# A change to a kernel

A Trainium2 kernel in raw Bass. Each change is traced through the code before it is run; then its result is given, and at the end why.

## The inputs

From the reference program:

~~~python
D_MODEL = 1024
BATCH = 1
SEQ = 256
DEPTH = 2
N_MIXERS = 2
CONV_WIDTH = 3
ATTN_GROUPS = ((128, 1), (512, 4), (2048, 16))
N_GROUPS = len(ATTN_GROUPS)
HEADS_PER_GROUP = 5
HEAD_DIM = 64
ATTN_WIDTH = N_GROUPS * HEADS_PER_GROUP * HEAD_DIM
ROPE_THETA = 10000.0
D_FF = 2816
N_EXPERTS = 8
TOP_K = 2
D_FF_EXPERT = 2816
RMS_EPS = 1e-6
N_EVEN = (DEPTH + 1) // 2
N_ODD = DEPTH // 2
GRID_W = 64
NA_HEADS = 4
SW_HEADS = 6
SW_KV_HEADS = 2
AX_HEADS = 6
AX_KV_HEADS = 2
MIX_WIDTH = (NA_HEADS + SW_HEADS + AX_HEADS) * HEAD_DIM
NA_WIN_ROWS = 8
NA_WIN_COLS = 16
SW_RADIUS = 128
BLOCK = 128
T5_BUCKETS = 32
T5_MAX_DIST = 128
FFN_HIDDEN = ((8 * D_MODEL + 3 * 256 - 1) // (3 * 256)) * 256
IN_SPLITS = (NA_HEADS * HEAD_DIM, NA_HEADS * HEAD_DIM, NA_HEADS * HEAD_DIM,
             SW_HEADS * HEAD_DIM, SW_KV_HEADS * HEAD_DIM, SW_KV_HEADS * HEAD_DIM,
             AX_HEADS * HEAD_DIM, AX_KV_HEADS * HEAD_DIM, AX_KV_HEADS * HEAD_DIM)
IN_WIDTH = sum(IN_SPLITS)
def setup_inputs(seed=0):
    out = dict(first_inputs(seed))
    for name, value in second_inputs(seed + 1).items():
        if name != "x":
            out[name + "_2"] = value
    return out
def setup_inputs(seed=0):
    import zlib
    import numpy as np
    out = dict(_drawn_inputs(seed))
    spreads = {}
    factors = {'g_attn_2': 8.0,
     'rpb_na_2': 5.952,
     'sink_sw_2': 8.0,
     't5_table_2': 7.857,
     'gq_ax_2': 8.0,
     'gk_ax_2': 8.0,
     'g_group_2': 8.0,
     'g_ffn_2': 8.0,
     'g_final_2': 5.45}
    for name, (base, spread) in spreads.items():
        noise = np.random.default_rng([zlib.crc32(name.encode()), seed]).standard_normal(out[name].shape)
        drawn = base * np.exp(spread * noise) if base else spread * noise
        out[name] = __import__('jax').numpy.asarray(drawn.astype(out[name].dtype))
    for name, factor in factors.items():
        out[name] = (out[name] * factor).astype(out[name].dtype)
    return out
~~~

## The kernel

This version passes the check below. Parts that the changes do not touch are left out, as marked.

~~~python
import math
from contextlib import ExitStack
import concourse.bass as bass
import numpy as np
from concourse import mybir
F32 = mybir.dt.float32
F32R = mybir.dt.float32r
I32 = mybir.dt.int32
U32 = mybir.dt.uint32
ALU = mybir.AluOpType
ACT = mybir.ActivationFunctionType
AXX = mybir.AxisListType.X
P = 128
S = 256
T = S // P
D = 1024
# ... lines 17 to 22 left out
HD = 64
# ... lines 24 to 26 left out
HG = 5
W1 = H1 * HD
QKV1 = 3 * W1
QKV2 = 2048
H2 = 16
SW = 128
GW = 64
KH = 4
REL = 2 * S - 1
UNIT = 1024
R = 11
# ... lines 38 to 42 left out
FFN_UNITS = STEPS * STEP_UNITS
# ... lines 44 to 48 left out
N_QKV1 = N_FFN0 + FFN_UNITS
N_WO1 = N_QKV1 + 24
N_MOE = N_WO1 + W1 // KR
assert N_MOE % R == 0 and N_MOE % H == 0 and FFN_UNITS % R == 0 and FFN_UNITS % H == 0
N_IN2, N_WO2, N_FFN2 = 0, 16, 24
LAYER_UNITS = N_FFN2 + FFN_UNITS
# ... lines 55 to 61 stand in the diff
        if j < STEPS:
            order += [("gu", j, u) for u in range(4)]
# ... lines 64 to 74 left out
MOD_ORDER = mod_order()
MOD_IN_CONV = MOD_GATE + MOD_COLS
MOD_FFN_FROM, MOD_FFN_OVER, MOD_SP_LATER = AHEAD + 2, 52, 2
# ... lines 78 to 83 stand in the diff
ROWS_NORMED = 20
# ... lines 85 to 91 stand in the diff
def constants():
    c = np.zeros((P, C_W), np.float32)
# ... lines 94 to 106 left out
    masks = [(k <= q) & (q - k <= 128), (k <= q) & ((q - k) % 4 == 0), (k <= q) & ((q - k) % 16 == 0)]
# ... lines 108 to 125 left out
def build(nc, g, out, ctx):
    def sb(name, shape, dt=F32):
        return ctx.enter_context(nc.sbuf_tensor(name, shape, dt))
    def sem(name):
        return ctx.enter_context(nc.semaphore(name))
# ... lines 131 to 146 left out
    raw = landing.enter_context(nc.sbuf_tensor("raw_units", [P, R, UNIT], F32))
# ... lines 148 to 163 left out
    qkv = mx("qkv", [P, T * QKV1])
    qkT = mx("qkT", [P, 16, S])
# ... lines 166 to 171 stand in the diff
    vecs = qkv[:, 700:700 + P]
    rope_ang = qkv[:, 900:900 + 4 * 32].rearrange("p (a t f) -> p a t f", a=2, t=T)
    rope_k = qkv[:, 1100:1100 + T * 32].rearrange("p (t f) -> p t f", t=T)
# ... lines 175 to 178 left out
    macc = ex("moe_sum", [P, T, D])
# ... lines 180 to 194 left out
    ps = ctx.enter_context(nc.psum_tensor("ps", [P, 8, 512], F32))
# ... lines 196 to 199 left out
    class Flow:
        def __init__(self, k):
            self.raw_in = [sem(f"raw_in{k}_{i}") for i in range(R)]
            self.hi = sem(f"unit_high{k}")
            self.lo = sem(f"unit_split{k}")
            self.used = sem(f"unit_used{k}")
# ... lines 206 to 210 left out
    fa, fb = Flow("A"), Flow("B")
# ... lines 212 to 222 left out
    s_mused, s_mred, s_gred = sem("mod_unit_used"), sem("mod_cols_in_psum"), sem("mod_gate_in_psum")
# ... lines 224 to 226 left out
    s_xn, s_htp, s_hth, s_htl = sem("xn_ready"), sem("hT_in_psum"), sem("hT_high_done"), sem("hT_split")
    s_part, s_res = sem("proj_part_in_psum"), sem("residual_rows_added")
    s_sq, s_rstd, s_xna = sem("squares_summed"), sem("rstd_ready"), sem("xn_scalar_half")
    s_haf = sem("hT_whole_out")
# ... lines 231 to 242 stand in the diff
    s_fg = sem("final_gain_in")
    s_now = sem("rank_gate_copied")
    s_rw, s_rwh, s_rws = sem("router_in_s"), sem("router_high_s"), sem("router_split_s")
    s_hb, s_hbe = sem("h_back_in_psum"), sem("h_tokens_ready")
# ... lines 247 to 252 left out
    s_yh, s_yl, s_scat, s_macc = sem("y_high_done"), sem("y_split"), sem("scattered"), sem("moe_added")
# ... lines 254 to 262 left out
    def issue_unit(eng, f, n0, k, it, src, rows=P, moe_end=0):
        n = n0 + k
        base = n - R + 1
        if f is fb and base <= 0:
            eng.wait_ge(fa.used, moe_end + base)
        elif not (isinstance(it, int) and base <= 0):
            eng.wait_ge(f.used, base + FFN_UNITS * it)
        slot = raw[:rows, n % R, :]
        for dst, s in src(slot):
            eng.dma_start(dst, s).then_inc(f.raw_in[n % R], 16)
# ... lines 273 to 289 left out
    for _ in range(2):
        loads_b += [1] * N_FFN2 + [2 if key[0] == "gu" else 1 for key in ORDER]
    in_b, _ = slot_table(loads_b)
# ... lines 293 to 299 left out
    def split_high(eng, f, n, it=0, rows=P, width=UNIT):
        sm, v = arrived(f, n, it)
        eng.wait_ge(sm, v)
        if not isinstance(it, int) or n >= H:
            eng.wait_ge(f.used, n - H + 1 + FFN_UNITS * it)
        eng.activation(whi[:rows, n % H, 0:width], raw[:rows, n % R, 0:width], ACT.Copy).then_inc(f.hi, 1)
    def split_low(eng, f, n, it=0, rows=P, width=UNIT):
        eng.wait_ge(f.hi, n + 1 + FFN_UNITS * it)
        eng.tensor_tensor(low[:rows, n % R, 0:width], raw[:rows, n % R, 0:width],
                          whi[:rows, n % H, 0:width].bitcast(F32), ALU.subtract).then_inc(f.lo, 1)
    def product(pe, dst, ah, al, bh, bl, start, stop, **kw):
        pe.matmul(dst, ah, bh, start=start, stop=False, **kw)
        pe.matmul(dst, ah, bl, start=False, stop=False, **kw)
        return pe.matmul(dst, al, bh, start=False, stop=stop, **kw)
    def ffn_source(wg, wu, wd):
        gv, uv = kp(wg), kp(wu)
        def src(k):
            kind, j, u = ORDER[k]
            if kind == "gu":
                def put(slot):
                    v = slot.rearrange("p (a b n) -> p a b n", a=2, b=2)
                    return [(v[:, :, 0, :], gv[:, 2 * u:2 * u + 2, j * FW:(j + 1) * FW]),
                            (v[:, :, 1, :], uv[:, 2 * u:2 * u + 2, j * FW:(j + 1) * FW])]
            else:
                def put(slot):
                    r0 = (j * FK + u) * P
# ... lines 326 to 331 stand in the diff
        else:
# ... lines 333 to 346 left out
    MAIN_COLS, MAIN_GATE = (0, 1, 2, 4, 5, 6, 7), (0, 1, 3, 4, 5, 6, 7)
# ... lines 348 to 353 left out
    def gu_bank(j, tiles):
# ... lines 355 to 360 stand in the diff
        sp.dma_start(table[:, :], g["c_table"]).then_inc(s_table, 16)
        mod_at = [0]
        def mods(n):
            for q in range(mod_at[0], mod_at[0] + n):
                m, _, k, third = MOD_ORDER[q]
                w = mod_source(m)[0]
                if q >= MOD_SLOTS:
                    sp.wait_ge(s_mused, q - MOD_SLOTS + 1)
                sp.dma_start(mod_in[:, q % MOD_SLOTS, :], w[k * P:(k + 1) * P, third * MOD_W:(third + 1) * MOD_W])\
                    .then_inc(s_min[q % MOD_SLOTS], 16)
            mod_at[0] += n
        def phase(f, n0, count, src, it=0, rows=P, between=0, moe_end=0, later=0, first=0):
            for k in range(first, count):
                issue_unit(sp, f, n0, k, it, src(k), rows, moe_end)
                mods(spread(between, MOD_FFN_OVER if count == FFN_UNITS else count, k - later))
        def blocks(w, width):
            s = blocks_source(w, width)
            return lambda k: simple(*s(k))
        def rows_of(w, rows=P):
            v = w.rearrange("(k p) n -> p k n", p=rows)
            return lambda k: (lambda slot: [(slot[:, :], v[:, k, :])])
        sp.dma_start(x[:, :, :], g["x"].rearrange("b (t p) d -> p (b t) d", p=P)).then_inc(s_x, 16)
# ... lines 383 to 400 stand in the diff
            if k >= SP_LATER:
                mods(CONV_MODS[k - SP_LATER + AHEAD] if k - SP_LATER + AHEAD < 24 else 1 if k < 29 else 0)
        phase(fa, N_FFN0, FFN_UNITS, ffn_source(g["ffn_w_gate"][0], g["ffn_w_up"][0], g["ffn_w_down"][0]),
              between=2 * (MOD_GATE + MOD_COLS), later=MOD_FFN_FROM + MOD_SP_LATER)
        phase(fa, N_QKV1, 24, blocks(g["attn_w_qkv"][0], 480))
        phase(fa, N_WO1, W1 // KR, rows_of(g["attn_w_o"][0], KR), rows=KR)
        mods(MOD_GATE + MOD_COLS)
        sp.wait_ge(s_pv, H1)
        sp.dma_start(final_gain[:, :], g["final_g"].partition_broadcast(P)).then_inc(s_fg, 16)
# ... lines 410 to 417 left out
        sp.wait_ge(s_flag, 1)
        more = sp.value_load(flag[0:1, 0:1], min_val=0, max_val=1)
        with sp.If(more > 0):
            with sp.Fori(E, 2 * E) as it:
                experts_pass(it, it - E)
        with sp.Else():
            sp.nop()
        for l in range(2):
            n0 = l * LAYER_UNITS
# ... lines 427 to 445 stand in the diff
            phase(fb, n0 + N_FFN2, FFN_UNITS, ffn2, first=3,
                  between=MOD_GATE + (MOD_COLS if l == 0 else 0), later=MOD_FFN_FROM + MOD_SP_LATER)
        sp.wait_ge(s_mused, len(MOD_ORDER))
        sp.dma_start(mod_in[:, 0, :], g["g_final_2"].partition_broadcast(P)).then_inc(s_fg, 16)
        for t in range(T):
            sp.wait_ge(s_fin, t + 1)
            sp.dma_start(out.rearrange("b (t p) d -> p (b t) d", p=P)[:, t, :], x[:, t, :]).then_inc(s_store, 16)
        sp.wait_ge(s_store, 16 * T)
    @block.gpsimd
    def _(pool):
# ... lines 456 to 464 left out
        for i, (at, n, src) in enumerate(rows):
            pool.dma_start(vecs[at:at + n, :], src).then_inc(s_vec[i], 16)
# ... lines 467 to 473 stand in the diff
        def zero_gate(m):
            i = MAIN_GATE.index(m)
# ... lines 476 to 494 left out
        for m in range(3, 8):
            zero_gate(m)
            if m < 7:
# ... lines 498 to 504 stand in the diff
        if not second:
# ... lines 506 to 527 left out
    def _(pe):
# ... lines 529 to 536 left out
        pe.matmul(ps[0:6, 6, 0:REL], qkT[0:33, 0, 0:6], qkv[0:33, 0:REL], start=True, stop=True).then_inc(s_bz, 1)
        def sum_cols(m):
# ... lines 539 to 545 left out
            last.then_inc(s_mred, 1)
# ... lines 547 to 569 left out
        def conv_in():
            for n in range(24):
                nb, kpair = n // 4, n % 4
                pe.wait_ge(fa.lo, N_CONV_IN + n + 1)
                if nb == 0:
                    pe.wait_ge(s_htl, HT(0) + 2 * kpair + 2)
# ... lines 576 to 579 left out
                for ci in range(4):
                    bank = 2 * (nb % 2) + ci // 2
                    dst = ps[:, bank, (ci % 2) * S:(ci % 2 + 1) * S]
# ... lines 583 to 588 left out
                last.then_inc(fa.used, 1)
        def project_out(f, n0, chunks, rows, ready, conv=False):
# ... lines 591 to 599 left out
            for k in range(chunks):
                pe.wait_ge(f.lo, n0 + k + 1)
                pe.wait_ge(*ready(k))
                if k < chunks - 2:
# ... lines 604 to 608 left out
                    last.then_inc(f.used, 1)
                if conv and k == 2:
                    sum_gate(0)
            for t in range(T):
                for half in range(2):
                    if (t, half) != (T - 1, 1):
                        unit(chunks - 2, t, half)
                        unit(chunks - 1, t, half).then_inc(s_part, 1)
# ... lines 617 to 627 stand in the diff
                    for t in range(T):
                        for kk in range(2):
                            k = 2 * kpair + kk
                            if b == 0 and t == 0:
                                pe.wait_ge(s_htl, HT(s) + k + 1)
                            last = product(pe, ps[:, 2 * (b % 2) + t, 0:width],
                                           hTh[:, k, t * P:(t + 1) * P], hTl[:, k, t * P:(t + 1) * P],
                                           whi[:, n % H, kk * width:(kk + 1) * width],
                                           low[:, n % R, kk * width:(kk + 1) * width],
                                           start=k == 0, stop=k == DC - 1)
                    last.then_inc(f.used, 1)
                    if (b, kpair) in beside:
                        beside[b, kpair]()
        def qk_transposes(a, first, end):
            second = a > 0
            for nth in range(first, end):
# ... lines 644 to 647 left out
                for i in range(2):
                    c = 2 * pair + i
                    for t in range(T):
                        at = i * S + t * P
                        dst = ps[:, 4 + nth % 4, at:at + P]
                        if not second:
                            base = (c % 8) * P + (W1 if c >= 8 else 0)
                            w = P if c % 8 < 7 else HD
                            src = qkv[:, t * QKV1 + base:t * QKV1 + base + w]
                            last = pe.transpose(dst[0:w], src, ident)
                        else:
                            if c < 12:
                                base = c * P if c < 4 else 768 + (c - 4) * P if c < 8 else 1408 + (c - 8) * P
                                src = qkv[:, t * QKV2 + base:t * QKV2 + base + P]
                            else:
                                at2 = 2 * QKV2 + ((c - 12) * T + t) * P
                                src = qkv[:, at2:at2 + P]
                            last = pe.transpose(dst, src, ident)
                last.then_inc(s_qtp, 1)
        def attention(a):
            second = a > 0
# ... lines 669 to 671 left out
            width = QKV2 if second else QKV1
            pairs = (n + 1) // 2
            pair = lambda p: range(2 * p, min(2 * p + 2, n)) if 0 <= p < pairs else ()
            for p in range(pairs + 2):
                if p and p < pairs:
                    pe.wait_ge(s_max, i0 + 2 * p)
                for qt in range(T):
                    for i in pair(p):
                        qc, qh, kc, kh, _ = heads[order[i]]
# ... lines 681 to 696 left out
                for j in pair(p - 2):
# ... lines 698 to 700 left out
                    for qt in range(T):
                        dst = ps[:, 2 * qt + h // 8, (h % 8) * HD:(h % 8 + 1) * HD]
# ... lines 703 to 721 left out
        def swiglu(f, n0, step0, tiles, it=0, first=(), hooks=None, gate=None):
            units, steps = FFN_UNITS * it, STEPS * it
            for j in range(STEPS + 2):
                if j < STEPS:
# ... lines 726 to 732 stand in the diff
                        pe.wait_ge(f.lo, n + 1 + units)
                        for t in range(tiles):
                            for kk in range(2):
                                if j == 0 and t == 0 and hooks is None:
                                    pe.wait_ge(s_htl, first_ht + 2 * u + kk + 1)
                                k = 2 * u + kk
                                last = product(pe, ps[:, gu_bank(j, tiles) + t, :],
# ... lines 740 to 743 left out
                        last.then_inc(f.used, 1)
# ... lines 745 to 760 left out
                if j >= 2:
# ... lines 762 to 771 left out
                    for kk in range(FK):
                        pe.wait_ge(f.lo, n0 + POS["down", i, kk] + 1 + units)
                        if i < STEPS - 1 or tiles == 1:
# ... lines 775 to 777 left out
                            last.then_inc(f.used, 1)
                    if i == STEPS - 1 and tiles == T:
                        for t in range(T):
                            for half in range(2):
# ... lines 782 to 784 left out
                                else:
                                    unit(0, t, half).then_inc(f.used, 1)
                                    unit(1, t, half).then_inc(f.used, 1)
# ... lines 788 to 794 left out
        pe.wait_ge(s_htl, HT(1))
# ... lines 796 to 799 left out
        swiglu(fa, N_FFN0, 0, T, gate=1)
        normed_T(2)
        def queries():
# ... lines 803 to 805 left out
        def keys():
            pe.wait_ge(s_q, 2)
            qk_transposes(0, 4, 8)
# ... lines 809 to 815 stand in the diff
        y_transposes(0)
        project_out(fa, N_WO1, W1 // KR, KR, lambda k: (s_yTl, k + 1))
# ... lines 818 to 820 left out
        for c in range(DC):
            pe.wait_ge(s_htl, HT(3) + c + 1)
# ... lines 823 to 825 left out
        def back(t, c0, c1):
            for c in range(c0, c1):
                last = pe.transpose(ps[:, 4 + 2 * t + c // 4, (c % 4) * P:(c % 4 + 1) * P],
                                    hf[:, c, t * P:(t + 1) * P], ident)
            return last
        back(0, 0, 4)
        pe.wait_ge(s_lge, 1)
        for t in range(T):
            last = pe.matmul(ps[:, 1, t * E:(t + 1) * E], act[0:2 * E, 0, t * P:(t + 1) * P],
# ... lines 835 to 847 stand in the diff
            pe.wait_ge(s_hot, value)
# ... lines 849 to 855 left out
        def scatter(t, yl_value, macc_value):
# ... lines 857 to 859 left out
            pe.wait_ge(s_macc, macc_value)
# ... lines 861 to 893 left out
        pe.wait_ge(s_macc, 1 + 2 * done)
# ... lines 895 to 901 left out
        for l in range(2):
            n0 = l * LAYER_UNITS
            s = 4 + 2 * l
# ... lines 905 to 922 stand in the diff
            y_transposes(1 + l)
            project_out(fb, n0 + N_WO2, DC, P, lambda k: (s_yTl, 2 * YT0[1 + l] + k + 1))
            sum_cols(s + 1)
            normed_T(s + 1)
            first_ht = HT(s + 1)
            swiglu(fb, n0 + N_FFN2, l * STEPS, T, gate=s + 1)
    @block.scalar
    def _(ac):
# ... lines 931 to 937 left out
        ac.dma_start(qkv[0:33, 0:REL], g["c_buckets"]).then_inc(s_hotb, 16)
        ac.dma_start(qkT[0:32, 0, 0:6], g["t5_table_2"]).then_inc(s_t5, 16)
        ac.dma_start(qkv[0:120, 600:631], g["rpb_na_2"].rearrange("l h a b -> (l h a) b")).then_inc(s_rpi, 16)
# ... lines 941 to 948 left out
        ac.dma_start(rpb_rev, qkv[0:120, 640:671]).then_inc(s_bw, 16)
        def mod_gate(m):
            ac.wait_ge(s_gred, m + 1)
            if m >= 1:
                ac.wait_ge(s_res, ROWS_NORMED if m == 4 else ROWS_DONE[m - 1])
# ... lines 954 to 969 left out
        def squares(before):
            for part in range(PARTS):
                t, half = part // 2, part % 2
                ac.wait_ge(s_res, before + part + 1)
# ... lines 974 to 979 left out
        def highs(f, n0, a, b, rows=P, width=UNIT):
            for k in range(a, b):
                split_high(ac, f, n0 + k, 0, rows, width)
        def swiglu(f, n0, step0, tiles, it=0, skip=0, hooks=None, opening=None):
# ... lines 984 to 1004 left out
        def attention(a, f, n_out, rows=P):
            second = a > 0
            order = head_order(second)
            n, i0 = len(order), HEADS_BEFORE[a]
            for p in range((n + 1) // 2):
                pair = range(2 * p, min(2 * p + 2, n))
                for i in pair:
                    h = order[i]
                    ac.wait_ge(s_max, i0 + i + 1)
                    for qt in range(T):
                        nk = key_tiles(second, qt) * P
                        last = ac.activation(prob[:, i % 2, qt, 0:nk], prob[:, i % 2, qt, 0:nk], ACT.Exp,
                                             bias=negm(qt, h), scale=-1.0, accum_out=sums(qt, h))
# ... lines 1018 to 1032 left out
        def yT_high(a):
            w = KR if a == 0 else P
            chunks = W1 // KR if a == 0 else DC
            for c in range(chunks):
                ac.wait_ge(s_yTp, YP0[a] + c // 2 + 1)
                src = ps[0:w, 4 + (c // 2) % 4, (c % 2) * S:(c % 2 + 1) * S]
# ... lines 1039 to 1054 left out
        for nb in range(6):
# ... lines 1056 to 1058 left out
            if nb < 4:
                ac.wait_ge(fa.used, N_CONV_IN + 4 * nb + 4)
                for i in range(2):
                    dst = (bT, cT)[nb // 2][:, (nb % 2) * 1024 + i * 512:(nb % 2) * 1024 + (i + 1) * 512]
# ... lines 1063 to 1080 left out
        swiglu(fa, N_FFN0, 0, T, skip=AHEAD, hooks={STEPS: lambda: mod_gate(1)})
# ... lines 1082 to 1088 left out
        for b in range(6):
# ... lines 1090 to 1096 left out
            if b >= 4:
                for pair in range(4 * (b - 4), 4 * (b - 3)):
                    ac.wait_ge(s_qtp, pair + 1)
                    src = ps[:, 4 + pair % 4, :]
# ... lines 1101 to 1143 left out
        def y_high(done):
            ac.wait_ge(fa.used, N_MOE + FFN_UNITS * done)
            ac.wait_ge(s_macc, 1 + 2 * done)
            ac.activation(yh[:, :], ps[:, 0:2, :].rearrange("p a b -> p (a b)"), ACT.Copy).then_inc(s_yh, 1)
# ... lines 1148 to 1156 left out
        ac.wait_ge(fa.used, N_MOE + FFN_UNITS * done)
        ac.wait_ge(s_macc, 1 + 2 * done)
        for half in range(2):
            ac.activation(yh[:, half * 512:(half + 1) * 512], ps[:, half, :], ACT.Copy).then_inc(s_yh, 1)
        for l in range(2):
# ... lines 1162 to 1164 left out
            if l == 0:
                junk = hf[:, :, :].rearrange("p a b -> p (a b)")
                for part in range(PARTS):
                    half, t = part // 2, part % 2
                    cut = slice(half * 512, (half + 1) * 512)
                    ac.wait_ge(s_res, ROWS_DONE[2] + 2 * part + 1)
                    ac.activation(xn[:, t, cut], x[:, t, cut], ACT.Square, scale=1.0 / 32,
                                  accum_out=small[:, 100 + 2 * half + t:101 + 2 * half + t]).then_inc(s_sq, 1)
                    ac.wait_ge(s_res, ROWS_DONE[2] + 2 * part + 2)
                    ac.activation(junk[:, part * 512:(part + 1) * 512], macc[:, t, cut], ACT.Square, scale=1.0 / 32,
                                  accum_out=small[:, 108 + 2 * half + t:109 + 2 * half + t]).then_inc(s_sq, 1)
                ac.wait_ge(s_rstd, s + 1)
                ac.activation(xn[:, 1, 0:512], macc[:, 1, 0:512], ACT.Copy, scale=small[:, 71:72]).then_inc(s_xna, 1)
# ... lines 1178 to 1183 left out
            ac.dma_start(masks[:, 0, :, :], g["c_masks"][:, 3]).then_inc(s_mask, 16)
            k = AHEAD
            def transposed(first, end):
                for nth in range(first, end):
                    pair = PAIRS[1 + l][nth]
                    ac.wait_ge(s_qtp, TRANS_BEFORE[1 + l] + nth + 1)
                    ac.activation(qkT[:, 2 * pair:2 * pair + 2, :].rearrange("p a b -> p (a b)"),
                                  ps[:, 4 + nth % 4, :], ACT.Copy).then_inc(s_qte, 1)
            for b in range(4):
                while k < min(4 * (b + 1) + LEAD, 16):
                    split_high(ac, fb, n0 + N_IN2 + k)
                    k += 1
                if b == 3:
                    transposed(0, 3)
# ... lines 1198 to 1203 stand in the diff
            ac.wait_ge(s_al, 2 + l)
            ac.activation(ale[:, :, 0:6], ale[:, :, 0:6], ACT.Exp).then_inc(s_ale, 1)
            for nth, (out_of, t, grp) in enumerate(((1, 0, 0), (2, 1, 0), (3, 0, 1), (3, 0, 2), (4, 1, 1))):
                c0, c1 = GROUPS[grp]
                ac.wait_ge(s_ho, 4 * l + out_of)
                ac.activation(qkT[:, 4 + 2 * nth:6 + 2 * nth, :].rearrange("p a b -> p (a b)")[:, 0:c1 - c0],
# ... lines 1210 to 1221 left out
    def _(ve):
# ... lines 1223 to 1247 left out
        ve.tensor_copy(qkv[0:120, 640:671], qkv[0:120, 600:631][:, ::-1]).then_inc(s_rpr, 1)
# ... lines 1249 to 1260 left out
        link(ve.scalar_tensor_tensor(out=sin_a, in0=rope_k[:, :, :], scalar=-c1, in1=cos_a, op0=ALU.mult, op1=ALU.add))
        link(ve.scalar_tensor_tensor(out=sin_a, in0=rope_k[:, :, :], scalar=-c2, in1=sin_a, op0=ALU.mult, op1=ALU.add))
        link(ve.scalar_tensor_tensor(out=sin_a, in0=rope_k[:, :, :], scalar=-c3, in1=sin_a, op0=ALU.mult, op1=ALU.add))
# ... lines 1264 to 1269 left out
        def mods(n):
            for q in range(mod_at[0], mod_at[0] + n):
                m, gate, k, third = MOD_ORDER[q]
                if not gate and (k, third) == (0, 0):
                    ve.wait_ge(*((s_bias3, 16) if m == 3 else (s_bias, 16 * (MAIN_COLS.index(m) + 1))))
                if gate and k == 0:
                    ve.wait_ge(*((s_gbias2, 16) if m == 2 else (s_gbias, 16 * (MAIN_GATE.index(m) + 1))))
                ve.wait_ge(s_min[q % MOD_SLOTS], 16 * (q // MOD_SLOTS + 1))
                if k >= 1:
                    ve.wait_ge(s_mused, q if gate else q - 1)
                acc = gate_acc(m) if gate else cols_acc(m)[:, third * MOD_W:(third + 1) * MOD_W]
                at = k if m < 4 else DC + k
                ve.scalar_tensor_tensor(out=acc, in0=mod_in[:, q % MOD_SLOTS, :], scalar=silu_c[:, at:at + 1],
                                        in1=acc, op0=ALU.mult, op1=ALU.add).then_inc(s_mused, 1)
            mod_at[0] += n
# ... lines 1285 to 1290 left out
        def residual(s, f=None, end=None):
            ve.wait_ge(s_mga, s + 1)
            before = ROWS_DONE[s] - PARTS
            for part in range(PARTS):
                t, half = part // 2, part % 2
                cut = slice(half * 512, (half + 1) * 512)
                src = macc[:, t, cut]
                if f is not None:
# ... lines 1299 to 1302 left out
                    src = ps[:, part, :]
# ... lines 1304 to 1306 left out
        def summed_rstd(before, done=None):
# ... lines 1308 to 1319 left out
        def norm(s, before=None):
# ... lines 1321 to 1326 left out
        def hT_low(s, whole=None, after=None):
            for c in range(DC):
                dst = whole[:, c, :] if whole is not None else act[:, c % 2, :]
# ... lines 1330 to 1339 left out
                ve.tensor_tensor(hTl[:, c, :], dst, hTh[:, c, :].bitcast(F32), ALU.subtract).then_inc(s_htl, 1)
                if after is not None and c in after:
                    after[c]()
            ve.wait_ge(s_htl, 8 * s + DC)
        def lows(f, n0, a, b, rows=P, width=UNIT):
            for k in range(a, b):
                split_low(ve, f, n0 + k, 0, rows, width)
        def last_two(f, n0, width=UNIT):
            return {3: lambda: lows(f, n0, 3, 4, P, width), 5: lambda: lows(f, n0, 4, AHEAD, P, width)}
        def swiglu(f, n0, step0, tiles, it=0, skip=0, hooks=None, between=0, opening=None):
            k = 0
            for j in range(STEPS + 2):
# ... lines 1352 to 1365 left out
                if 1 <= j <= STEPS:
                    i = j - 1
                    ve.wait_ge(f.ath, step0 + i + 1 + STEPS * it)
                    ve.tensor_tensor(aTl[:, i % 2, :, 0:tiles * P],
                                     ps[:, 6, :].rearrange("p (k s) -> p k s", k=FK)[:, :, 0:tiles * P],
                                     aTh[:, i % 2, :, 0:tiles * P].bitcast(F32), ALU.subtract).then_inc(f.atl, 1)
                if hooks is not None and j in hooks:
                    hooks[j]()
        def rotate(view_a, view_b, cs, sn, shape):
# ... lines 1375 to 1379 left out
            for dst, v, w in ((tmp[0], view_a, cs), (tmp[1], view_b, sn), (tmp[2], view_b, cs), (tmp[3], view_a, sn)):
                ve.tensor_tensor(dst, v, w, ALU.mult).then_inc(dch, 1)
# ... lines 1382 to 1387 left out
        def rope_first(part):
            for t in range(T):
                v = qkv[:, t * QKV1 + part * W1:t * QKV1 + (part + 1) * W1].rearrange("p (h a b) -> p h a b", h=H1, a=2)
# ... lines 1391 to 1397 stand in the diff
            n, i0 = len(order), HEADS_BEFORE[a]
# ... lines 1399 to 1405 stand in the diff
                        if h < 4:
# ... lines 1407 to 1413 stand in the diff
                    if i >= 2:
                        ve.wait_ge(s_ptp, i0 + i - 1)
                    for qt in range(T):
                        nk = key_tiles(second, qt) * P
                        if not second:
                            bias = masks[:, h // HG, qt, 0:nk]
# ... lines 1420 to 1426 stand in the diff
                        ins = ve.tensor_tensor_reduce(
                            out=prob[:, i % 2, qt, 0:nk], in0=ps[:, 4 + i % 2, qt * S:qt * S + nk], in1=bias,
                            scale=-0.125, scalar=least, op0=ALU.add, op1=ALU.min, accum_out=xstat[:, 0, qt, h:h + 1])
                        if qt < T - 1:
# ... lines 1431 to 1437 left out
        def beside_heads(a, f, n0, rows=P):
            def beside(p):
# ... lines 1440 to 1443 left out
        def yT_low(a):
            w = KR if a == 0 else P
            chunks = W1 // KR if a == 0 else DC
            for pair in range(chunks // 2):
                ve.wait_ge(s_yTh, 2 * YT0[a] + 2 * pair + 2)
                for c in (2 * pair, 2 * pair + 1):
                    src = ps[0:w, 4 + pair % 4, (c % 2) * S:(c % 2 + 1) * S]
                    hi = hTh[0:w, c, :].bitcast(F32)
                    if a == 0:
                        ve.tensor_tensor(hTl[0:w, c, :], src, hi, ALU.subtract).then_inc(s_yTl, 1)
# ... lines 1454 to 1532 left out
        hT_low(1, after=last_two(fa, N_FFN0))
        swiglu(fa, N_FFN0, 0, T, skip=AHEAD, between=2 * (MOD_GATE + MOD_COLS))
# ... lines 1535 to 1539 left out
        hT_low(2, after=last_two(fa, N_QKV1, 960))
# ... lines 1541 to 1577 left out
        def heads_out(a, done):
            order = head_order(a > 0)
            n = len(order)
            for b in range(2):
                h0, h1 = 8 * b, min(8 * b + 8, n)
                ve.wait_ge(s_pv, HEADS_BEFORE[a] + 1 + max(order.index(h) for h in range(h0, h1)))
# ... lines 1584 to 1613 left out
        for at, nth in ((4, 0), (7, 1)):
            last = ve.tensor_tensor(rt[:, at, :, :], i8, rt[:, 3, :, nth:nth + 1].broadcast_to((P, T, E)), ALU.is_equal)
        link(last)
# ... lines 1617 to 1622 stand in the diff
        link(ve.tensor_scalar(rank[:, :, 0:E], rank[:, :, 0:E], -1000.0, None, ALU.add))
        for t in range(T):
# ... lines 1625 to 1634 left out
        for half in range(2):
            ve.wait_ge(s_xeh, half + 1)
# ... lines 1637 to 1643 stand in the diff
        link(ve.tensor_tensor(rt[:, 10, :, 0:1], rt[:, 9, :, 0:1], rt[:, 6, :, 0:1], ALU.mult))
        each_tile(lambda t: ve.tensor_scalar(rt[:, 11, t, :], rt[:, 4, t, :], rt[:, 9, t, 0:1], None, ALU.mult))
        for t in range(T):
            for at in (0, E):
                last = ve.scalar_tensor_tensor(out=gts[:, t, at:at + E], in0=rt[:, 7, t, :],
                                               scalar=rt[:, 10, t, 0:1], in1=rt[:, 11, t, :], op0=ALU.mult, op1=ALU.add)
# ... lines 1650 to 1656 stand in the diff
            ve.wait_ge(s_scat, value)
            ve.scalar_tensor_tensor(out=macc[:, t, :], in0=ps[:, 2:4, :].rearrange("p a b -> p (a b)"),
                                    scalar=now[:, 1, t:t + 1], in1=macc[:, t, :], op0=ALU.mult, op1=ALU.add)\
                .then_inc(s_macc, 1)
        def expert(it):
            def next_hot():
                ve.wait_ge(s_hTp, it + 1)
                ve.wait_ge(s_macc, 3 + 2 * it)
# ... lines 1665 to 1693 left out
        ve.wait_ge(s_macc, 1 + 2 * done)
# ... lines 1695 to 1703 left out
        for part in range(PARTS):
# ... lines 1705 to 1709 left out
            ve.tensor_tensor(x[:, t, cut], x[:, t, cut], xn[:, t, cut], ALU.add).then_inc(s_res, 1)
            ve.wait_ge(s_res, ROWS_DONE[2] + 2 * part + 1)
            ve.tensor_tensor(macc[:, t, cut], x[:, t, cut], final_gain[:, cut], ALU.mult).then_inc(s_res, 1)
        lows(fb, N_IN2, 0, 1)
        for l in range(2):
            n0 = l * LAYER_UNITS
            s = 4 + 2 * l
            if l == 0:
                mod_cols(s)
                sums, inv = small[:, 64:68], small[:, 68:72]
                ve.wait_ge(s_sq, ROWS_DONE[3] + PARTS)
# ... lines 1721 to 1726 left out
                ve.tensor_scalar(xn[:, 0, :], macc[:, 0, :], small[:, 70:71], None, ALU.mult).then_inc(s_xn, 1)
                ve.tensor_scalar(xn[:, 1, 512:D], macc[:, 1, 512:D], small[:, 71:72], None, ALU.mult).then_inc(s_xn, 1)
# ... lines 1729 to 1732 left out
            else:
                norm(s, ROWS_DONE[4])
                mod_cols(s)
                hT_low(s, after=last_two(fb, n0 + N_IN2))
            mods(sum(spread(MOD_GATE, 16, i) for i in range(AHEAD)))
            for i in range(2):
                link(ve.memset(act[:, i, :], 0.0))
            ve.wait_ge(s_small[2], 16)
            link(ve.tensor_scalar(small[:, 20:26], sinks[:, l, :], -1.0, None, ALU.mult))
# ... lines 1742 to 1748 stand in the diff
                    link(ve.tensor_tensor(sq(t), ax(t), ax(t), ALU.mult))
                    link(ve.reduce_sum(ssx[:, 0, 8 * t:8 * t + 8], sq(t), AXX))
                link(ve.tensor_scalar(ssx[:, 0, :], ssx[:, 0, :], 1.0 / HD, EPS, ALU.mult, ALU.add))
                rsqrt(ssx[:, 0, :], ssx[:, 1, :], ssx[:, 2, :], ssx[:, 3, :])
                lows(fb, n0 + N_IN2, 12, 14)
# ... lines 1754 to 1768 left out
            for b in range(4):
                while k < min(4 * (b + 1) + LEAD, 16):
                    if k < 12:
# ... lines 1772 to 1780 stand in the diff
                        for t in range(T):
                            at = 2 * QKV2 + (grp * T + t) * P
                            for i in range(2):
                                last = ve.tensor_copy(qkv[:, at + i * HD:at + (i + 1) * HD],
                                                      qkv[:, t * QKV2 + c + (1 - i) * HD:t * QKV2 + c + (2 - i) * HD])
# ... lines 1786 to 1842 left out
~~~

## The check

Each version is built for the chip and then run in the instruction-level simulator with its race detector on. The run must end, and the outputs must be finite and agree with the reference within bounds. A version can fail by a data race, a semaphore race, a deadlock, NaN or inf, wrong values, a read of memory that it has not written, or a refusal by the build. The simulator fills memory that was never written with NaN and refuses most reads of bytes that still belong to an earlier tile.

## Change 1, to the kernel above

~~~diff
--- before.py
+++ after.py
@@ -55,7 +55,7 @@
 V_NORM, V_C, V_CONV, V_GA, V_GF, V_GG, V_ROWS = 0, 32, 48, 72, 88, 104, 120
 C_ID, C_ONE, C_LT, C_IO, C_I8, C_FREQ, C_COS, C_SIN = 0, 128, 256, 384, 512, 520, 552, 616
 C_ST = 680
-C_W = 688
+C_W = 696
 def ffn_order():
     order = []
     for j in range(STEPS + 2):
@@ -78,6 +78,7 @@
 ORDER_IN2 = (2, 3, 0, 1)
 CONV_MODS = [0] * AHEAD + [(4 * k + 4) // 3 - (4 * k) // 3 for k in range(15)] + [0] * (24 - AHEAD - 15)
 SP_LATER = 6
+BIAS_SLOTS = 4
 PARTS = 4
 PSUM_RESIDUALS = (0, 1, 2, 4, 5, 6, 7)
 ROWS_DONE = [4, 8, 12, 16, 24, 28, 32, 36]
@@ -85,7 +86,7 @@
 HEAD_ORDER = (10, 1, 0, 11, 12, 3, 2, 13, 14, 5, 4, 15, 6, 7, 8, 9)
 BIASED = [h for h in HEAD_ORDER if h < 10]
 HEAD_MODS = [(1, 1, 1, 2, 2, 2, 2, 2), (1, 1, 1, 1, 1, 2, 2, 1), (1, 1, 1, 1, 1, 2, 2, 1)]
-WO1_MODS, ROUTER_MODS, WO2_MODS = 8, 3, 6
+WO1_MODS, WO2_MODS = 11, 6
 RSQRT_SEED, RSQRT_C, RSQRT_D = 1597177856.0, 1.5324765, 0.532356
 def spread(total, count, k):
     return (k + 1) * total // count - k * total // count if 0 <= k < count else 0
@@ -166,6 +167,7 @@
     masks = mx("masks", [P, 3, T, S])
     prob_both = mx("prob", [P, 4 * T * S])
     prob = prob_both[:, 0:2 * T * S].rearrange("p (i t s) -> p i t s", i=2, t=T)
+    more_bias = qkv[:, 2 * QKV2 + 4 * P:2 * QKV2 + 4 * P + 2 * T * S].rearrange("p (i t s) -> p i t s", i=2, t=T)
     probT = prob_both[:, 2 * T * S:4 * T * S].rearrange("p (i a b) -> p i a b", i=2, a=4)
     gate_acc2 = qkT[:, 12:16, :].rearrange("p a b -> p (a b)")
     cols_acc3 = prob_both
@@ -231,12 +233,13 @@
     s_cva, s_cvd, s_cy, s_cyT = sem("conv_bc_out"), sem("conv_gated"), sem("conv_high"), sem("conv_split")
     s_cve = sem("conv_v_out")
     s_qa, s_qd, s_q = sem("qkv_tile0_out"), sem("qkv_tile1_out"), sem("qkv_ready")
+    s_qc = sem("third_block_tile1_out")
     s_qtp, s_qte = sem("qkT_in_psum"), sem("qkT_out")
     s_sc_ps, s_max, s_exp = sem("scores_in_psum"), sem("max_ready"), sem("exp_done")
     s_ptp, s_pte, s_pv = sem("probT_in_psum"), sem("probT_out"), sem("pv_in_psum")
     s_y, s_yTp, s_yTh, s_yTl = sem("y_ready"), sem("yT_in_psum"), sem("yT_high"), sem("yT_split")
     s_mask = sem("masks_in")
-    s_bin = [sem("bias_in0"), sem("bias_in1")]
+    s_bin = [sem(f"bias_in{i}") for i in range(BIAS_SLOTS)]
     s_al, s_ale = sem("lse_ready"), sem("lse_exp_done")
     s_ho, s_gsq = sem("heads_scaled"), sem("group_squares_summed")
     s_rot = sem("rope_angles"), sem("rope_tables")
@@ -326,6 +329,7 @@
                     return [(slot[:, :], wd[r0:r0 + P, :])]
             return put
         return src
+    HT = lambda s: 8 * s
     def mod_source(m):
         if m < 4:
             w, b = g["mod_w"][m // 2, m % 2], g["mod_b"][m // 2, m % 2:m % 2 + 1]
@@ -355,6 +359,9 @@
         if tiles == T:
             return 0 if j == 0 else 4
         return 4 + j % 2
+    def bias_slot(nth):
+        i = nth % BIAS_SLOTS
+        return masks[:, 1 + i, :, :] if i < 2 else more_bias[:, i - 2, :, :]
     block = ctx.enter_context(nc.Block())
     @block.sync
     def _(sp):
@@ -383,18 +390,18 @@
         mods(MOD_COLS)
         def bias_load(a, nth):
             l = a - 1
-            slot, i = nth % 2, BIASED[nth]
+            slot, i = nth % BIAS_SLOTS, BIASED[nth]
             if i < 4:
                 for t in range(T):
                     for r2 in range(2):
                         off = ((l * 4 + i) * 15 + 7 - (2 * t + r2)) * 31 - 48
                         src = bass.AP(tensor=rpb_rev.tensor, offset=off, ap=[[1, GW], [31, KH], [1, GW]])
-                        dst = masks[r2 * GW:(r2 + 1) * GW, 1 + slot, t, :].rearrange("p (a b) -> p a b", a=KH)
+                        dst = bias_slot(nth)[r2 * GW:(r2 + 1) * GW, t, :].rearrange("p (a b) -> p a b", a=KH)
                         sp.dma_start(dst, src).then_inc(s_bin[slot], 16)
             else:
                 for t in range(T):
                     src = bass.AP(tensor=scratch.tensor, offset=(i - 4) * REL + P * t, ap=[[1, P], [1, S]])
-                    sp.dma_start(masks[:, 1 + slot, t, :], src).then_inc(s_bin[slot], 16)
+                    sp.dma_start(bias_slot(nth)[:, t, :], src).then_inc(s_bin[slot], 16)
         conv_in, conv_out = blocks(g["conv_w_in"][0], 512), rows_of(g["conv_w_out"][0])
         for k in range(32):
             issue_unit(sp, fa, N_CONV_IN, k, 0, conv_in(k) if k < 24 else conv_out(k - 24))
@@ -427,19 +434,19 @@
             phase(fb, n0 + N_IN2, 16, lambda k: blocks(g["w_in_2"][l], 512)(4 * ORDER_IN2[k // 4] + k % 4),
                   between=MOD_GATE, moe_end=N_MOE + E * FFN_UNITS + E * FFN_UNITS * more)
             ffn2 = ffn_source(g["w_gu_2"][l][:, 0:F], g["w_gu_2"][l][:, F:2 * F], g["w_down_2"][l])
-            sp.wait_ge(s_res, ROWS_DONE[2] + PARTS)
+            sp.wait_ge(s_rstd, 5)
             sp.wait_ge(s_max, HEADS_BEFORE[1 + l])
-            bias_load(1 + l, 0)
-            bias_load(1 + l, 1)
+            for nth in range(BIAS_SLOTS):
+                bias_load(1 + l, nth)
             phase(fb, n0 + N_WO2, 8, rows_of(g["w_o_2"][l]))
             mods(HEAD_MODS[1 + l][0] + HEAD_MODS[1 + l][1])
             phase(fb, n0 + N_FFN2, 3, ffn2)
             for p in range(H2 // 2):
                 for i in (2 * p, 2 * p + 1):
                     h = HEAD_ORDER[i]
-                    if h < 10 and BIASED.index(h) + 2 < 10:
+                    if h < 10 and BIASED.index(h) + BIAS_SLOTS < 10:
                         sp.wait_ge(s_max, HEADS_BEFORE[1 + l] + i + 1)
-                        bias_load(1 + l, BIASED.index(h) + 2)
+                        bias_load(1 + l, BIASED.index(h) + BIAS_SLOTS)
                 if p + 2 < H2 // 2:
                     mods(HEAD_MODS[1 + l][p + 2])
             mods(WO2_MODS)
@@ -467,7 +474,8 @@
         def zero_cols(m):
             i = MAIN_COLS.index(m)
             if i:
-                pool.wait_ge(s_mred, MAIN_COLS[i - 1] + 1)
+                pool.wait_ge(s_mred, 4 if MAIN_COLS[i - 1] == 2 else MAIN_COLS[i - 1] + 1)
+                pool.wait_ge(s_htl, HT(MAIN_COLS[i - 1] + 1))
             pool.memset(mod_acc[:, 0:2 * D], 0.0).then_inc(s_az, 1)
             pool.wait_ge(s_az, i + 1)
             pool.dma_start(mod_acc[0:1, 0:2 * D], mod_source(m)[1][:, 0:2 * D]).then_inc(s_bias, 16)
@@ -498,7 +506,6 @@
                 zero_cols(m + 1)
     def mods_done(m, gate):
         return m * (MOD_COLS + MOD_GATE) + MOD_COLS + (MOD_GATE if gate else 0)
-    HT = lambda s: 8 * s
     HAF = lambda s: 8 * s - (4 if s > 3 else 0)
     def head_list(second):
         heads = []
@@ -617,11 +624,11 @@
                     else:
                         unit(chunks - 2, t, half).then_inc(f.used, 1)
                         unit(chunks - 1, t, half).then_inc(f.used, 1)
-        def project_in(f, n0, nblocks, width, s, q0, beside):
+        def project_in(f, n0, nblocks, width, s, q0, d0, beside):
             for b in range(nblocks):
                 if b >= 2:
                     pe.wait_ge(s_qa, q0 + b - 1)
-                    pe.wait_ge(s_qd, q0 + b - 1)
+                    pe.wait_ge(s_qd, d0 + b - 1)
                 for kpair in range(4):
                     n = n0 + 4 * b + kpair
                     pe.wait_ge(f.lo, n + 1)
@@ -726,7 +733,7 @@
                     if j == 0:
                         for sm, v in first:
                             pe.wait_ge(sm, v)
-                    else:
+                    elif j > 1 or tiles == 1:
                         pe.wait_ge(f.act, step0 + j + steps - (1 if tiles == 1 else 0))
                     for u in range(4):
                         n = n0 + POS["gu", j, u]
@@ -809,7 +816,7 @@
         def gate2():
             pe.wait_ge(s_htl, HT(3))
             sum_gate(2)
-        project_in(fa, N_QKV1, 6, 480, 2, 0, {(1, 3): gate2, (4, 0): queries, (5, 1): keys})
+        project_in(fa, N_QKV1, 6, 480, 2, 0, 0, {(1, 3): gate2, (4, 0): queries, (5, 1): keys})
         pe.wait_ge(s_qa, 6)
         pe.wait_ge(s_qd, 6)
         attention(0)
@@ -835,13 +842,14 @@
                              table[0:2 * E, C_ST:C_ST + E], start=True, stop=True)
         last.then_inc(s_lgt, 1)
         back(0, 4, 8).then_inc(s_hb, 1)
-        back(1, 0, 8).then_inc(s_hb, 1)
+        back(1, 0, 4)
         pe.wait_ge(s_msk, 1)
         lower = table[:, C_LT:C_LT + P]
         m0, m1 = rt[:, 0, 0, :], rt[:, 0, 1, :]
         pe.matmul(ps[:, 1, 2 * E:3 * E], lower, m0, start=True, stop=True)
         pe.matmul(ps[:, 1, 3 * E:4 * E], ones, m0, start=True, stop=False)
         pe.matmul(ps[:, 1, 3 * E:4 * E], lower, m1, start=False, stop=True).then_inc(s_rk, 1)
+        back(1, 4, 8).then_inc(s_hb, 1)
         pe.matmul(ps[:, 0, 0:E], ones, m0, start=True, stop=False)
         pe.matmul(ps[:, 0, 0:E], ones, m1, start=False, stop=True).then_inc(s_rk, 1)
         def gather(value, halves=False):
@@ -905,18 +913,18 @@
             if l == 0:
                 sum_cols(s)
             normed_T(s)
-            q0 = 6 + 4 * l
+            q0, d0 = 6 + 4 * l, 6 + 3 * l
             def first_pairs():
                 pe.wait_ge(s_htl, HT(s + 1))
                 pe.wait_ge(s_qa, q0 + 3)
-                pe.wait_ge(s_qd, q0 + 3)
+                pe.wait_ge(s_qc, l + 1)
                 qk_transposes(1 + l, 0, 3)
-            project_in(fb, n0 + N_IN2, 4, 512, s, q0, {(3, 2): first_pairs})
+            project_in(fb, n0 + N_IN2, 4, 512, s, q0, d0, {(3, 2): first_pairs})
             sum_gate(s)
             pe.wait_ge(s_q, 3 + l)
             qk_transposes(1 + l, 3, 6)
             pe.wait_ge(s_qa, q0 + 4)
-            pe.wait_ge(s_qd, q0 + 4)
+            pe.wait_ge(s_qd, d0 + 3)
             qk_transposes(1 + l, 6, 7)
             pe.wait_ge(s_mga, s + 1)
             attention(1 + l)
@@ -1198,6 +1206,9 @@
                 ac.wait_ge(fb.used, n0 + N_IN2 + 4 * b + 4)
                 c = ORDER_IN2[b]
                 ac.activation(qkv[:, c * 512:(c + 1) * 512], ps[:, 2 * (b % 2), :], ACT.Copy).then_inc(s_qa, 1)
+                if b == 2:
+                    ac.activation(qkv[:, QKV2 + c * 512:QKV2 + (c + 1) * 512], ps[:, 2 * (b % 2) + 1, :], ACT.Copy)\
+                        .then_inc(s_qc, 1)
             mod_gate(s)
             transposed(3, 7)
             attention(1 + l, fb, n0 + N_WO2)
@@ -1391,7 +1402,7 @@
                 cs = rope_cs[:, 0, t, :][:, None, :].broadcast_to((P, H1, 32))
                 sn = rope_cs[:, 1, t, :][:, None, :].broadcast_to((P, H1, 32))
                 rotate(v[:, :, 0, :], v[:, :, 1, :], cs, sn, (P, H1, 32))
-        BIN = [[0], [0]]
+        BIN = [[0] for _ in range(BIAS_SLOTS)]
         def attention(a, beside):
             second = a > 0
             order = head_order(second)
@@ -1399,7 +1410,8 @@
             for p in range((n + 1) // 2):
                 for i in range(2 * p, min(2 * p + 2, n)):
                     h = order[i]
-                    slot = BIASED.index(h) % 2 if second and h < 10 else 0
+                    nth = BIASED.index(h) if second and h < 10 else 0
+                    slot = nth % BIAS_SLOTS
                     if second and h < 10:
                         BIN[slot][0] += 64 if h < 4 else 32
                         ve.wait_ge(s_bin[slot], BIN[slot][0])
@@ -1407,7 +1419,7 @@
                             ve.wait_ge(s_max, i0 + i)
                             link(ve.scalar_tensor_tensor(
                                 out=gu_silu[:, :, :].rearrange("p t (a b) -> p (t a) b", b=GW),
-                                in0=masks[:, 1 + slot, :, :].rearrange("p t (a b) -> p (t a) b", b=GW)[:, :, ::-1],
+                                in0=bias_slot(nth).rearrange("p t (a b) -> p (t a) b", b=GW)[:, :, ::-1],
                                 scalar=8.0, in1=masks[:, 0, :, :].rearrange("p t (a b) -> p (t a) b", b=GW),
                                 op0=ALU.mult, op1=ALU.add))
                     ve.wait_ge(s_sc_ps, i0 + i + 1)
@@ -1420,7 +1432,7 @@
                         elif h < 4:
                             bias = gu_silu[:, qt, 0:nk]
                         elif h < 10:
-                            bias = masks[:, 1 + slot, qt, ::-1]
+                            bias = bias_slot(nth)[:, qt, ::-1]
                         else:
                             bias = act[:, qt, 0:nk]
                         least = small[:, 16 + h:17 + h] if second and 4 <= h < 10 else 3e38
@@ -1617,6 +1629,7 @@
         ve.tensor_tensor(rt[:, 0, :, :], rt[:, 4, :, :], rt[:, 7, :, :], ALU.add).then_inc(s_msk, 1)
         ve.tensor_tensor(rt[:, 5, :, 0:1], rt[:, 2, :, 1:2], rt[:, 2, :, 0:1], ALU.subtract).then_inc(s_le, 1)
         ve.wait_ge(s_msk, 1)
+        ve.memset(macc[:, 1, :], 0.0).then_inc(s_macc, 1)
         ve.wait_ge(s_rk, 1)
         link(ve.scalar_tensor_tensor(out=rank[:, :, 0:E], in0=ps[:, 1, 2 * E:4 * E].rearrange("p (t e) -> p t e", t=T),
                                      scalar=1000.0, in1=rt[:, 0, :, :], op0=ALU.add, op1=ALU.mult))
@@ -1637,7 +1650,6 @@
             ve.tensor_tensor(hTl[:, 4 * half:4 * half + 4, 0:P], ps[:, 2 + half, :].rearrange("p (c s) -> p c s", c=4),
                              hTh[:, 4 * half:4 * half + 4, 0:P].bitcast(F32), ALU.subtract).then_inc(s_xel, 1)
         lows(fa, N_MOE, 3, AHEAD)
-        ve.memset(macc[:, 1, :], 0.0).then_inc(s_macc, 1)
         ve.wait_ge(s_lex, 1)
         link(ve.tensor_scalar(rt[:, 9, :, 0:1], rt[:, 6, :, 0:1], 1.0, None, ALU.add))
         link(ve.reciprocal(rt[:, 9, :, 0:1], rt[:, 9, :, 0:1]))
@@ -1650,7 +1662,6 @@
         link(last)
         ve.tensor_scalar(rank[:, :, E:2 * E], rank[:, :, 0:E], -float(P), None, ALU.add)
         link(ve.memset(rank[:, :, 2 * E:2 * E + 1], -1000.0))
-        mods(ROUTER_MODS)
         ve.wait_ge(s_flag, 1)
         more = ve.value_load(flag[0:1, 0:1], min_val=0, max_val=1)
         def add_scattered(t, value):
@@ -1742,7 +1753,7 @@
             q0 = 6 + 4 * l
             def axial_norm_and_rope():
                 ve.wait_ge(s_qa, q0 + 2)
-                ve.wait_ge(s_qd, q0 + 2)
+                ve.wait_ge(s_qd, 6 + 3 * l + 2)
                 ax = lambda t: qkv[:, t * QKV2 + 1408:t * QKV2 + 1920].rearrange("p (h d) -> p h d", d=HD)
                 sq = lambda t: xn[:, t, 0:512].rearrange("p (h d) -> p h d", d=HD)
                 for t in range(T):
@@ -1772,9 +1783,11 @@
                         split_low(ve, fb, n0 + N_IN2 + k)
                     mods(spread(MOD_GATE, 16, k))
                     k += 1
-                ve.wait_ge(fb.used, n0 + N_IN2 + 4 * b + 4)
-                c = ORDER_IN2[b]
-                ve.tensor_copy(qkv[:, QKV2 + c * 512:QKV2 + (c + 1) * 512], ps[:, 2 * (b % 2) + 1, :]).then_inc(s_qd, 1)
+                if b != 2:
+                    ve.wait_ge(fb.used, n0 + N_IN2 + 4 * b + 4)
+                    c = ORDER_IN2[b]
+                    ve.tensor_copy(qkv[:, QKV2 + c * 512:QKV2 + (c + 1) * 512], ps[:, 2 * (b % 2) + 1, :])\
+                        .then_inc(s_qd, 1)
                 if b == 1:
                     axial_norm_and_rope()
                     for grp, c in ((0, 1152), (1, 1792)):
~~~

### Trace

1. Hunks in order.
- `C_W` 688 to 696: width of `table` and `c_table`.
- `BIAS_SLOTS = 4`. `WO1_MODS` 8 to 11, `ROUTER_MODS` removed.
- `more_bias`: a view of `qkv` from column 2*2048+512 = 4608, 1024 wide.
- New semaphore `s_qc`; `s_bin` grows from two to four. `HT` moves up; `bias_slot` is new.
- `bias_load` writes through `bias_slot`, prefetching four. The SP wait becomes `s_rstd` 5.
- Pool `zero_cols`: `s_mred` 4 after column set 2, plus a wait on `s_htl`.
- `project_in` takes `d0` for `s_qd`; ACT copies tile 1 of block 2 and increments `s_qc`; VE skips it.
- PE `swiglu`: no `f.act` wait before the gate/up products at j=1 with two tiles.
- Router: `back(1, ...)` is split round the rank matmuls. The VE memset of `macc[:, 1, :]` moves up.

2. Table. `C_ST + E` = 688 is still inside 696. The producer is `np.zeros((P, C_W))`, and the DMA copies the whole of it. Growth is 32 bytes per partition.

3. Bounds of `more_bias`. W1 = 15*64 = 960, QKV1 = 2880, so `qkv` has 5760 columns; the view ends at 5632. The swapped key copies start at 4096 + (grp*T+t)*128 and end at 4608. Projection tiles end at 4096. Transposes of c=12,13 read 4096..4607. There is no overlap with these accesses. In each slot t has stride 256, a 64 and b 1, so `"p t (a b) -> p (t a) b"` merges.

4. Can a prefetch hit live bytes in layer l=0? `wait_ge(s_max, HEADS_BEFORE[1])` is already met after the first attention. `mx` and `ex` buffers may share storage. VE and ACT still read `macc` after `s_rstd` 5, for `xn`. But SP first finishes `phase(fb, N_IN2, 16)`: unit 15 has base 15-11+1 = 5, so it waits for `fb.used` >= 5. Unit 0 to 3 products wait for every `s_htl` up to HT(4)+8, which needs all transposes of `xn`, so those `macc` reads have ended. The ACT squares into `junk` precede `s_rstd` through `s_sq`. Attention 0's PE reads of `qkv` precede `fb.used`. Closed for the printed readers.

5. Slot counts. `BIASED` = 1,0,3,2,5,4,6,7,8,9. Slot 0 serves nth 0 (64), 4 (+32=96), 8 (128); slot 1 serves nth 1, 5, 9 likewise; slot 2 nth 2, 6 (64, 96); slot 3 nth 3, 7. `BIN` adds 64 for h<4, otherwise 32: four and two DMAs of 16. The load of nth+4 waits for `s_max` of the head that used nth, and VE had waited for that slot's full count before that head. Two loads on one semaphore are never in flight together, so the Trainium skill's warning on shared DMA semaphores (DMA: Bandwidth & Descriptors) is met. In layer l=1, `s_max` >= 31 comes first and `BIN` carries on.

6. Could SP starve VE? The first four loads precede WO2 units. The FFN2 prefetch's last unit, 26, waits for `fb.used` 16, reached when projection ends, before any head needs a later bias. nth 4 waits for the head of nth 0, whose bias is already requested. No cycle.

7. `zero_cols`. The added `s_htl` waits are 8, 16, 24, 40, 48, 56. Column set 1 is accumulated beside conv, set 2 in the first FFN, set 4 in attention 0, set 5 in attention l=0, 6 in its FFN, 7 in attention l=1: each after the hT of the preceding site. Is `s_mred` >= 4 met before VE needs set 4 in attention 0? `sum_cols(3)` is in lines left out. Its accumulator is `cols_acc3 = prob_both`, which attention 0 overwrites with probabilities, so correct values need that sum before attention 0. A sum placed after `project_out` would hang, but it would also have read destroyed data in the passing version. Closed by that alias.

8. Mod counts. `HEAD_MODS[0]` sums to 13; 13+11 = 24 as 13+8+3 was, equal to SP's `MOD_GATE + MOD_COLS` after WO1. SP issues them in `MOD_ORDER` and waits only for `s_mused`.

9. `s_qd` counts. Attention 0 leaves 6. For l=0, `d0` = 6 and blocks 0,1,3 give 7,8,9; for l=1, 9 then 10,11,12. `project_in` b=2 waits for `d0+1`, b=3 for `d0+2`: blocks 0 and 1, right for banks 0-1 and 2-3. The last wait, `d0+3`, is block 3. `axial_norm_and_rope` waits for 6+3l+2, its own two copies. An absolute `s_qd` wait in left-out lines cannot be checked.

10. ACT's added copy. It follows the `fb.used` n0+12 wait, reads bank 1 and writes `qkv[:, 2048:2560]`, while PE writes banks 2 and 3. VE's next read there, at b=3, is bank 3 against ACT's bank 2. Bank separation satisfies the Trainium skill's PSUM page. The consumers are PE transposes: `first_pairs` waits for `s_qc` l+1 at (3,2), before any of them. The later probability-value writes in banks 0-3 follow too. VE, skipping b=2, loses the wait on `fb.used`; its lows still wait for `f.hi`, behind raw arrival and the `used` wait that freed the slot.

11. `swiglu` j=1. `gu_bank` gives banks 0,1 at j=0 and 4,5 at j=1, so step 0's act reads do not collide. Banks 4,5 held earlier hT transposes; j=0 waited for all eight `s_htl`. At j=2 the wait is `step0+2`, guarding banks 4,5 and, for down products, banks 0,1. Did the dropped wait also cover the transposes of step 0's activation? Their lines are left out. With tiles=1 the gate/up wait is one less than needed for them, and at j=STEPS there is none, so a shared transpose path has to have its own wait.

12. Router PE order. Tile 1 columns 0..3 go to bank 6, 4..7 to bank 7; the final increment follows both, so `s_hb` 2 still means complete. PE now waits for `s_msk` before `s_hb` 2. A cycle would need VE's masks to depend on `s_hb` 2; the printed mask line uses only `rt`, and the evacuating lines are left out. The rank values still get `s_rk` 1 then 2 in order.

13. Early memset. `s_macc` reaches 1 before VE reads banks 2,3 for `hTl`. Does scatter then overwrite them? The first scatter comes in PE's order after the first expert's gate/up matmuls, which need that split tile, so the read is earlier. `macc` storage: VE had logits from PE, issued after `project_out(0)`; the Trainium skill says MATMULs complete in program order, so PE's attention reads are over. VE's later accumulation follows `s_scat`.

14. Forecast. No certain fault appears. The riskiest new access is the four-deep prefetch into `more_bias`, closed by `fb.used` >= 5 from unit 15 and by columns 4608..5632 lying above the copies. Remaining doubt lies in unseen waits on `s_qd`, `s_hb` and `s_mred`. The version is expected to pass.

Verdict before the run: it passes the check (chance of passing: 79 in 100).

### Result

The version passed the check. It also gave the right result on a Trainium2 chip.

## Why change 1 passed

A near version failed with a semaphore race:

~~~text
SemaphoreRace: Activation (I-12680) increments semaphore 198:qkv_tile1_out from 8 to 9 and is not ordered after DVE (I-16128)'s wait for it >= 8, which can be met by DVE (I-16125) (incremented it to 8) and also by this update: on hardware the wait may pass after either.
~~~

From that version to this one (the hunks that bear on the fault; one other is left out):

~~~diff
--- before.py
+++ after.py
@@ -234,4 +234,5 @@
     s_cve = sem("conv_v_out")
     s_qa, s_qd, s_q = sem("qkv_tile0_out"), sem("qkv_tile1_out"), sem("qkv_ready")
+    s_qc = sem("third_block_tile1_out")
     s_qtp, s_qte = sem("qkT_in_psum"), sem("qkT_out")
     s_sc_ps, s_max, s_exp = sem("scores_in_psum"), sem("max_ready"), sem("exp_done")
@@ -624,9 +625,9 @@
                         unit(chunks - 2, t, half).then_inc(f.used, 1)
                         unit(chunks - 1, t, half).then_inc(f.used, 1)
-        def project_in(f, n0, nblocks, width, s, q0, beside):
+        def project_in(f, n0, nblocks, width, s, q0, d0, beside):
             for b in range(nblocks):
                 if b >= 2:
                     pe.wait_ge(s_qa, q0 + b - 1)
-                    pe.wait_ge(s_qd, q0 + b - 1)
+                    pe.wait_ge(s_qd, d0 + b - 1)
                 for kpair in range(4):
                     n = n0 + 4 * b + kpair
@@ -913,16 +914,16 @@
                 sum_cols(s)
             normed_T(s)
-            q0 = 6 + 4 * l
+            q0, d0 = 6 + 4 * l, 6 + 3 * l
             def first_pairs():
                 pe.wait_ge(s_htl, HT(s + 1))
                 pe.wait_ge(s_qa, q0 + 3)
-                pe.wait_ge(s_qd, q0 + 3)
+                pe.wait_ge(s_qc, l + 1)
                 qk_transposes(1 + l, 0, 3)
-            project_in(fb, n0 + N_IN2, 4, 512, s, q0, {(3, 2): first_pairs})
+            project_in(fb, n0 + N_IN2, 4, 512, s, q0, d0, {(3, 2): first_pairs})
             sum_gate(s)
             pe.wait_ge(s_q, 3 + l)
             qk_transposes(1 + l, 3, 6)
             pe.wait_ge(s_qa, q0 + 4)
-            pe.wait_ge(s_qd, q0 + 4)
+            pe.wait_ge(s_qd, d0 + 3)
             qk_transposes(1 + l, 6, 7)
             pe.wait_ge(s_mga, s + 1)
@@ -1208,5 +1209,5 @@
                 if b == 2:
                     ac.activation(qkv[:, QKV2 + c * 512:QKV2 + (c + 1) * 512], ps[:, 2 * (b % 2) + 1, :], ACT.Copy)\
-                        .then_inc(s_qd, 1)
+                        .then_inc(s_qc, 1)
             mod_gate(s)
             transposed(3, 7)
@@ -1753,5 +1754,5 @@
             def axial_norm_and_rope():
                 ve.wait_ge(s_qa, q0 + 2)
-                ve.wait_ge(s_qd, q0 + 2)
+                ve.wait_ge(s_qd, 6 + 3 * l + 2)
                 ax = lambda t: qkv[:, t * QKV2 + 1408:t * QKV2 + 1920].rearrange("p (h d) -> p h d", d=HD)
                 sq = lambda t: xn[:, t, 0:512].rearrange("p (h d) -> p h d", d=HD)
~~~

The easiest place to break was the handover of block 2's tile 1 copy from DVE to Activation. In the near version that copy also incremented `s_qd`. The message names Activation's 8 to 9 update beside DVE's wait for 8, in layer 0 the `q0 + 2` in `axial_norm_and_rope`.

Nothing orders the two. Activation's copy waits for `fb.used`, and PE's block 2 needs only `s_qd` 7, from DVE's block 0. Activation could therefore supply the eighth count before DVE's block 1 copy completed. PE's block 3 waited for the same count of 8. A stale read by DVE itself is not certain: the printed function runs two operations on tile 0 before it reads tile 1, and the Trainium skill's page on VectorE reports that one intervening DVE operation removes the staleness it measured.

Here `.then_inc(s_qc, 1)` takes Activation's copy off `s_qd`, which leaves DVE as its only printed incrementer in this projection; with `if b != 2` DVE adds three counts per layer. The counts follow: layer 0 gives 7, 8, 9 from `d0` = 6, and layer 1 gives 10, 11, 12 from 9. `pe.wait_ge(s_qc, l + 1)` guards the transposes. The second `s_qc` increment comes only after layer 1's `fb.used` wait, which needs PE to be past its first `s_qc` wait. The deciding rule, that a wait which one increment can meet must not also be met by another one that is not ordered after that wait, comes from the message.

The trace in hindsight. Steps 9 and 10 carried the pass: they recount `s_qd` as 7, 8, 9 and 10, 11, 12 and place `s_qc` before the first transposes. Neither asks what a shared semaphore would do, and step 14 names the prefetch into `more_bias` as the riskiest access instead. Step 7 (where `sum_cols(3)` stands), step 8 (`MOD_GATE`, `MOD_COLS`), step 11 (the activation transposes), step 12 (the evacuation) and step 13 (the logits) rested partly on left-out lines. The result settles, for the simulator's check, the open doubts over `s_qd`, `s_hb` and `s_mred`; the chip run showed the right result.

To carry over. When one copy of a counted series moves to another engine, check each wait on the old semaphore for an unordered increment from the new engine that could meet it, then recount every wait after the split.
